# A change to a kernel

A Trainium2 kernel in Tile. Each change is traced through the code before it is run; then its result is given, and at the end why.

## The inputs

From the reference program:

~~~python
D_MODEL = 1024
BATCH = 1
SEQ = 512
DEPTH = 2
D_MIX = D_MODEL
N_HEADS = 8
N_KV_HEADS = 2
HEAD_DIM = 64
D_ATTN = N_HEADS * HEAD_DIM
D_KV = N_KV_HEADS * HEAD_DIM
D_SSM = D_MIX - D_ATTN
SSM_GROUP = 16
N_SSM_GROUPS = D_SSM // SSM_GROUP
SSM_STATE = 64
N_DIR = 2
WINDOW = 128
BLOCK = 128
N_BUCKETS = 32
MAX_DISTANCE = 128
D_FF = 2816
D_IN = D_ATTN + 2 * D_KV + D_SSM
EPS = 1e-6
NEG_INF = -1e30
kernel_name = "hymba_swa_s5_macaron_encoder"
_first_inputs = setup_inputs
_narrow_inputs = setup_inputs
~~~

The reference program's inputs, by name, type and shape:

~~~text
x: float32 [1, 512, 1024]
rel_bias_table: float32 [32, 8]
ffn1_norm: float32 [2, 1024]
ffn1_w_gate: float32 [2, 1024, 2816]
ffn1_w_up: float32 [2, 1024, 2816]
ffn1_w_down: float32 [2, 2816, 1024]
mix_norm: float32 [2, 1024]
w_in: float32 [2, 1024, 1280]
attn_sink: float32 [2, 8]
ssm_a_re: float32 [2, 2, 32, 64]
ssm_a_im: float32 [2, 2, 32, 64]
ssm_log_dt: float32 [2, 2, 32]
ssm_b_re: float32 [2, 2, 32, 64, 16]
ssm_b_im: float32 [2, 2, 32, 64, 16]
ssm_c_re: float32 [2, 2, 32, 16, 64]
ssm_c_im: float32 [2, 2, 32, 16, 64]
ssm_d: float32 [2, 512]
ssm_w_glu: float32 [2, 512, 512]
ssm_b_glu: float32 [2, 512]
attn_out_norm: float32 [2, 512]
ssm_out_norm: float32 [2, 512]
w_out: float32 [2, 1024, 1024]
ffn2_norm: float32 [2, 1024]
ffn2_w_gate: float32 [2, 1024, 2816]
ffn2_w_up: float32 [2, 1024, 2816]
ffn2_w_down: float32 [2, 2816, 1024]
final_norm: float32 [1024]
~~~

## The kernel

This version passes the check below. Parts that the changes do not touch are left out, as marked.

~~~python
import math
import numpy as np
import concourse.bass as bass
import concourse.tile as tile
from concourse import mybir
F32 = mybir.dt.float32
F32R = mybir.dt.float32r
I32 = mybir.dt.int32
AF = mybir.ActivationFunctionType
ALU = mybir.AluOpType
PSUM = bass.MemoryType.PSUM
DRAM = bass.MemoryType.DRAM
P = 128
T = 512
D = 1024
KD = D // P
L = 2
DFF = 2816
NF = DFF // P
FGROUPS = ((0, 8), (8, 7), (15, 7))
NH = 8
G = 32
NC = 64
EPS = 1e-6
NEG = -1e30
GC_FFN1, GC_MIX, GC_ATT, GC_SSM, GC_FFN2, GC_BGLU, GC_L = 0, 8, 16, 20, 24, 32, 36
GC_FIN = GC_L * L
GC_N = GC_FIN + 8
CW = 2048
RAW_N, W_N = 2, 2
TCKW = {"schedule_with_timeline_sim": True}
N_BLK = 16
N_CONST = 640
ORDER = """
# ... lines 35 to 38 left out
POOL_SPLIT = {("u", 0, 0), ("u", 0, 1), ("u", 2, 0), ("q", 0, 0), ("q", 0, 1), ("q", 2, 1), ("glu", 0, 1),
              ("ws", 0, 1), ("ws", 4, 0), ("wa", 0, 1), ("wa", 4, 1)}
POOL_Q = ((2, 1), (3, 1))
ADD_V = ((0, 7), (5, 7))
STARTX = ((0, 1), (1, 1), (2, 2), (4, 2), (6, 2))
def weight_chunks():
    out = []
    for l in range(L):
        for which in (0, 1):
            if which == 1:
                out += [("u", (l, 0), 2048), ("u", (l, 2), 2048), ("kv", (l,), 2048),
                        ("q", (l, 0), 2048), ("q", (l, 2), 2048)]
                out += [("glu", (l,), 2048), ("ws", (l, 0), 2048), ("ws", (l, 4), 2048),
# ... lines 52 to 58 left out
class Emit:
    def __init__(self, nc, tc, I, out, sb, psum, dram):
        self.nc, self.tc, self.I, self.out = nc, tc, I, out
        self.T, self.V, self.S, self.G, self.SP = nc.tensor, nc.vector, nc.scalar, nc.gpsimd, nc.sync
# ... lines 63 to 81 left out
    def slot(self, n=1, r=False):
        best = None
        if n < 4:
            for i, (t, rt, fr) in self.open.items():
                if rt != r:
                    continue
                for s in range(5 - n):
                    w = fr[s:s + n]
                    if None in w:
                        continue
                    k = (max(0, max(w) - self.clock + 12), sum(f is not None for f in fr))
                    if best is None or k < best[0]:
                        best = (k, i, s)
        nfree = [i for i in range(N_BLK) if self.blk_free[i] is not None]
        if best is None or (best[0][0] > 0 and len(nfree) > 3):
            if best is None or nfree:
                assert nfree, ("no free block", n, r, [(rt, fr) for _, rt, fr in self.open.values()])
                i = min(nfree, key=lambda j: self.blk_free[j])
                self.blk_free[i] = None
                self.serial += 1
                t = self.sb.tile([P, 4 * T], F32R if r else F32, tag=f"b{i}", bufs=1, name=f"blk{self.serial}")
                self.open[i] = (t, r, [-100] * 4)
                best = (None, i, 0)
                self.peak = max(self.peak, len(self.open))
        _, i, s = best
        t, _, fr = self.open[i]
        for j in range(s, s + n):
            fr[j] = None
        v = t[:, s * T:(s + n) * T]
        if r:
            v = v.bitcast(F32)
        self.where[id(v)] = (i, s, n, v)
        return v
    def free(self, *ts):
        for t in ts:
            i, s, n, _ = self.where.pop(id(t))
            self.clock += 1
            fr = self.open[i][2]
            for j in range(s, s + n):
                fr[j] = self.clock
            if None not in fr:
                del self.open[i]
                self.blk_free[i] = self.clock
    def bank(self):
        b = min((f, i) for i, f in enumerate(self.bank_free) if f is not None)[1]
        self.bank_free[b] = None
        t = self.PS[:, b, :]
        self.where[id(t)] = (b, t)
        return t
    def bfree(self, *ts):
        for t in ts:
            b, _ = self.where.pop(id(t))
            self.clock += 1
            self.bank_free[b] = self.clock
    def set_bg(self, gen, steps, points):
        self.bg = gen
        self.bg_at, self.bg_n, self.bg_rate = 0, 0, steps / points
    def step(self, n=1):
        if self.bg is None:
            return
        self.bg_n += n
        while self.bg is not None and self.bg_at < self.bg_n * self.bg_rate:
            self.bg_at += 1
            if next(self.bg, self) is self:
                self.bg = None
    def drain(self):
        while self.bg is not None:
            self.step()
    def w_load(self, upto):
        while self.loaded < min(upto, len(self.chunks)):
            i = self.loaded
            n = self.chunks[i][2]
            t = self.sb.tile([P, CW], F32, tag="raw", bufs=RAW_N, name=f"raw{i}")
            src = self.I["w"][self.choff[i]:self.choff[i] + n * P].rearrange("(p c) -> p c", p=P)
            self.SP.dma_start(out=t[:, :n], in_=src)
            self.raw[i] = t
            self.loaded += 1
    def w_split(self, upto):
        while self.split < min(upto, len(self.chunks)):
# ... lines 161 to 164 left out
            hi = self.sb.tile([P, CW], F32R, tag="whi", bufs=W_N, name=f"whi{i}")
            lo = self.sb.tile([P, CW], F32R, tag="wlo", bufs=W_N, name=f"wlo{i}")
            for a in (0, n // 2):
                c = slice(a, a + n // 2)
                self.S.copy(hi[:, c], raw[:, c])
                kind, args, _ = self.chunks[i]
                eng = self.G if (kind, sum(args[1:]), int(a > 0)) in POOL_SPLIT else self.V
                eng.tensor_tensor(out=lo[:, c], in0=raw[:, c], in1=hi[:, c].bitcast(F32), op=ALU.subtract)
            self.wt[i] = (hi[:, :n], lo[:, :n])
            self.split += 1
    def w_next(self, kind):
        i = self.used
        assert self.chunks[i][0] == kind, (self.chunks[i], kind)
        self.used += 1
        self.w_split(i + 2)
        self.w_load(i + 2 + RAW_N)
        return self.wt.pop(i)
    def mm3(self, out, wh, wl, xh, xl, start, stop):
        t = self.T
        t.matmul(out, wh, xh, start=start, stop=False)
        t.matmul(out, wh, xl, start=False, stop=False)
        t.matmul(out, wl, xh, start=False, stop=stop)
    def const(self, n):
        a = self.cpos
        self.cpos += n
        assert self.cpos <= N_CONST
        return self.ctile[:, a:a + n]
    def setup(self, st):
        I, V, S, SP, Gp = self.I, self.V, self.S, self.SP, self.G
        self.cpos = 0
        self.ctile = self.sb.tile([P, N_CONST], F32, name="consts")
        self.xt = self.sb.tile([P, KD, T], F32, name="xtile")
        self.x = [self.xt[:, d] for d in range(KD)]
        self.gains = self.const(GC_N)
        self.ident = self.const(P)
        self.ones = self.const(1)
        self.sink = self.const(L * NH)
# ... lines 202 to 204 left out
        self.bias = self.sb.tile([P, NH, 384], F32, name="biast")
        self.s5d = {}
        S.dma_start(out=self.gains, in_=I["gains"])
        V.memset(self.ones, 1.0)
        S.copy(self.sgn, self.ones)
        V.memset(self.sgn[0:64], 1.0)
        V.memset(self.sgn[64:P], -1.0)
        n = CW // 4
        raw = self.sb.tile([P, CW], F32, tag="raw", bufs=RAW_N, name="raw0")
        hi = self.sb.tile([P, CW], F32R, tag="whi", bufs=W_N, name="whi0")
        lo = self.sb.tile([P, CW], F32R, tag="wlo", bufs=W_N, name="wlo0")
# ... lines 216 to 221 left out
        for j in range(4):
            c = slice(j * n, (j + 1) * n)
            S.copy(hi[:, c], raw[:, c])
            V.tensor_tensor(out=lo[:, c], in0=raw[:, c], in1=hi[:, c].bitcast(F32), op=ALU.subtract)
            for d in (2 * j, 2 * j + 1):
# ... lines 227 to 232 left out
        self.loaded = self.split = 1
        SP.dma_start(out=self.ident, in_=I["ident"])
        SP.dma_start(out=self.sink, in_=bass.AP(I["sink"].tensor, I["sink"].offset, [[0, P], [1, L * NH]]))
        SP.dma_start(out=self.delta, in_=I["delta"])
        SP.dma_start(out=self.dcol, in_=I["dcol"])
    def x_hi(self, d, st):
        if d % 4 == 0:
            st["blk"] += [self.slot(4, True), self.slot(4, True)]
        hi, lo = (x[:, (d % 4) * T:(d % 4 + 1) * T] for x in st["blk"][-2:])
        self.S.activation(hi.bitcast(F32R), self.x[d], AF.Copy, scale=self.gains[:, st["g"] + d:st["g"] + d + 1])
        st["h"].append((hi, lo))
    def x_lo(self, d, st):
        hi, lo = st["h"][d]
        self.V.scalar_tensor_tensor(lo.bitcast(F32R), self.x[d], self.gains[:, st["g"] + d:st["g"] + d + 1], hi,
                                    op0=ALU.mult, op1=ALU.subtract)
    def x_sq(self, d, st):
        sq = self.slot()
        self.S.activation(sq, self.x[d], AF.Square)
        st["sq"].append(sq)
    def x_acc(self, d, st, eng):
        if d:
            acc, sq = st["sq"][0], st["sq"][d]
            eng.tensor_tensor(out=acc, in0=acc, in1=sq, op=ALU.add)
            self.free(sq)
    def x_first(self, d, st):
        if st["h"] is not None:
            self.x_hi(d, st)
        self.x_sq(d, st)
        if st["h"] is None:
            self.S.activation(self.x[d], self.x[d], AF.Copy, scale=self.gains[:, st["g"] + d:st["g"] + d + 1])
    def x_second(self, d, st, eng):
        if st["h"] is not None:
            self.x_lo(d, st)
        self.x_acc(d, st, eng)
    def after(self, st):
        def f(d):
            self.x_first(d, st)
            if d:
                self.x_second(d - 1, st, self.G)
            if d == KD - 1:
                self.x_second(d, st, self.V)
        return f
    def rstd_a(self, acc, n, w=T):
        V = self.V
        b = self.bank()
        c = w // P
        for j in range(c):
# ... lines 280 to 282 left out
        V.tensor_scalar(m, b[:, 0:c], 1.0 / n, EPS, op0=ALU.mult, op1=ALU.add)
        self.bfree(b)
        V.tensor_scalar(y.bitcast(I32), m.bitcast(I32), -0.5, 1597463007.0, op0=ALU.mult, op1=ALU.add)
        for _ in range(3):
# ... lines 287 to 290 left out
    def rstd_b(self, s, w=T):
        b = self.bank()
        for j in range(w // P):
            self.T.transpose(b[:, j * P:(j + 1) * P], s[:, 4 + j:5 + j].to_broadcast([P, P]), self.ident)
        self.free(s)
        R = self.slot()
        self.S.copy(R[:, 0:w], b[:, 0:w])
        self.bfree(b)
        return R
    def ffn(self, st, after, tail=None):
        V, S = self.V, self.S
        h = st["h"]
        R = None
        for f0, nf in FGROUPS:
            act = []
            for f in range(f0, f0 + nf):
                wh, wl = self.w_next("gu")
                pg, pu = self.bank(), self.bank()
                def mm(ps, half, ks):
                    for k in ks:
                        c = (half * KD + k) * P
                        self.mm3(ps, wh[:, c:c + P], wl[:, c:c + P], h[k][0].bitcast(F32R), h[k][1].bitcast(F32R),
                                 k == 0, k == KD - 1)
                if f == 0:
# ... lines 315 to 317 left out
                    R = self.rstd_b(dg)
                    self.free(st["sq"][0])
                    mm(pg, 0, (KD - 1,))
                    mm(pu, 1, (KD - 1,))
                else:
                    mm(pg, 0, range(KD))
                    self.step()
                    mm(pu, 1, range(KD))
                s = self.slot()
                V.tensor_tensor(out=s, in0=pg, in1=R, op=ALU.mult)
                self.bfree(pg)
                S.activation(s, s, AF.Silu)
                V.tensor_tensor(out=s, in0=pu, in1=s, op=ALU.mult)
                self.bfree(pu)
                hi, lo = self.slot(1, True), self.slot(1, True)
                S.copy(hi.bitcast(F32R), s)
                V.tensor_tensor(out=lo.bitcast(F32R), in0=s, in1=hi, op=ALU.subtract)
                self.free(s)
# ... lines 336 to 340 left out
            for dp in range(4):
# ... lines 342 to 345 left out
                for dd in range(2):
                    d = 2 * dp + dd
                    ps = self.bank()
                    for j in range(nf):
                        c = (dd * nf + j) * P
# ... lines 351 to 353 left out
                    V.scalar_tensor_tensor(t, ps, 0.5, R, op0=ALU.mult, op1=ALU.mult)
                    self.bfree(ps)
                    (V if last else self.G).tensor_tensor(out=self.x[d], in0=self.x[d], in1=t, op=ALU.add)
                    self.free(t)
                    if last:
# ... lines 359 to 363 left out
    def bias_steps(self):
        I, V = self.I, self.V
# ... lines 366 to 373 left out
        yield
        b = self.bank()
        self.T.matmul(b[0:8, 0:511], tab[0:32], oh[0:32, 0:511], start=True, stop=True)
        yield
        V.tensor_tensor(out=mk[0:8, 0:511], in0=b[0:8, 0:511], in1=mk[0:8, 0:511], op=ALU.add)
        self.bfree(b)
        yield
        W = 511
        bd = self.dram.tile([NH, W], F32, name="biasd")
        rep = self.dram.tile([NH, P, W], F32, name="biasrep")
# ... lines 384 to 391 left out
    def cmul(self, eng, o, a, b, t, conj=False):
        M, A, B = ALU.mult, ALU.add, ALU.subtract
        if conj:
            A, B = B, A
        eng.tensor_tensor(out=o[0], in0=a[0], in1=b[0], op=M)
        eng.tensor_tensor(out=t, in0=a[1], in1=b[1], op=M)
        eng.tensor_tensor(out=o[0], in0=o[0], in1=t, op=B)
        eng.tensor_tensor(out=o[1], in0=a[0], in1=b[1], op=M)
        eng.tensor_tensor(out=t, in0=a[1], in1=b[0], op=M)
        eng.tensor_tensor(out=o[1], in0=o[1], in1=t, op=A)
    def exp_parts(self, x, w, R):
        V = self.V
        k, r, p, k2 = R(w), R(w), R(w), R(w)
        magic = 12582912.0
        V.tensor_scalar(k, x, 1.4426950408889634, magic, op0=ALU.mult, op1=ALU.add)
# ... lines 407 to 417 left out
        V.tensor_scalar(k2.bitcast(I32), k, 127.0, 8388608.0, op0=ALU.add, op1=ALU.mult)
        yield
        return p, k2
    def sincos(self, th, w, R):
        V = self.V
# ... lines 423 to 433 left out
        V.tensor_scalar(r, r, 0.5, None, op0=ALU.mult)
        yield
        V.tensor_tensor(out=z, in0=r, in1=r, op=ALU.mult)
# ... lines 437 to 442 left out
        V.scalar_tensor_tensor(s, s, 1.0, r, op0=ALU.add, op1=ALU.mult)
# ... lines 444 to 447 left out
        V.scalar_tensor_tensor(c, c, 1.0, s, op0=ALU.add, op1=ALU.mult)
        V.tensor_scalar(c, c, 2.0, None, op0=ALU.mult)
# ... lines 450 to 452 left out
    def s5_steps(self, l):
        V, S, Gp, SP, TE, dr = self.V, self.S, self.G, self.SP, self.T, self.dram
        ed = dr.tile([4, P, 2, 1024], F32, name=f"ed{l}")
        fd = dr.tile([4, P, 2, 1024], F32, name=f"fd{l}")
        td = dr.tile([P, G, P], F32, name=f"td{l}")
        tb = dr.tile([4, P, 3, T], F32, name=f"tb{l}")
        kd = dr.tile([16, 2, G, 144], F32, name=f"kd{l}")
        self.s5d[l] = (ed, fd, td, tb)
        sm = self.slot(4)
        pos = [0]
        def R(w=G):
            pos[0] += w
            assert pos[0] <= 4 * T
            return sm[:, pos[0] - w:pos[0]]
        par = R(3 * G)
        are, aim, ldt = (par[:, i * G:(i + 1) * G] for i in range(3))
# ... lines 469 to 476 left out
        V.scalar_tensor_tensor(dt, em, 1.0, k2, op0=ALU.add, op1=ALU.mult)
        ea, th = R(), R(2 * G)
        V.tensor_tensor(out=ea, in0=dt, in1=are, op=ALU.mult)
        V.tensor_tensor(out=th[:, 0:G], in0=dt, in1=aim, op=ALU.mult)
# ... lines 481 to 484 left out
        V.scalar_tensor_tensor(mag, em, 1.0, k2, op0=ALU.add, op1=ALU.mult)
        V.tensor_tensor(out=em, in0=em, in1=k2, op=ALU.mult)
# ... lines 487 to 497 left out
        V.tensor_tensor(out=pwv[:, 1, 1], in0=mag, in1=s1, op=ALU.mult)
        nr, den, t, kre, kim = R(), R(), R(), R(), R()
        V.scalar_tensor_tensor(nr, v1, 1.0, em1, op0=ALU.add, op1=ALU.mult)
        V.tensor_tensor(out=nr, in0=nr, in1=v1, op=ALU.add)
        yield
        ni = pwv[:, 1, 1]
        V.tensor_tensor(out=den, in0=are, in1=are, op=ALU.mult)
        V.tensor_tensor(out=t, in0=aim, in1=aim, op=ALU.mult)
        V.tensor_tensor(out=den, in0=den, in1=t, op=ALU.add)
        V.reciprocal(den, den)
        yield
        self.cmul(V, (kre, kim), (are, aim), (nr, ni), t, conj=True)
        V.tensor_tensor(out=kre, in0=kre, in1=den, op=ALU.mult)
        V.tensor_tensor(out=kim, in0=kim, in1=den, op=ALU.mult)
        yield
        tmp = self.slot()
        def pwr(a, n):
            return pwv[:, 0, a:a + n], pwv[:, 1, a:a + n]
        for a, n in ((1, 1), (2, 2), (4, 4)):
            m = tuple(x.to_broadcast([P, n, G]) for x in pwr(a, 1))
            self.cmul(V, pwr(a + 1, n), m, pwr(1, n), tmp[:, 0:n * G].rearrange("p (n g) -> p n g", n=n))
            yield
# ... lines 520 to 531 left out
        def g16(x):
            return x.rearrange("p (g h) -> p g h", h=16)
        def gb(x):
            return x.rearrange("p (g o) -> p g o", o=1).to_broadcast([P, G, 16])
        bb = self.slot(4)
        bbr, bbi, bpr, bpi = (bb[:, i * T:(i + 1) * T] for i in range(4))
        self.cmul(V, (g16(bbr), g16(bbi)), (gb(kre), gb(kim)), (g16(Br), g16(Bi)), g16(tmp))
        yield
        self.cmul(V, (g16(bpr), g16(bpi)), (gb(cph), gb(sph)), (g16(bbr), g16(bbi)), g16(tmp), conj=True)
# ... lines 541 to 545 left out
        V.tensor_tensor(out=rho, in0=mag, in1=mag, op=ALU.mult)
        V.tensor_tensor(out=rho, in0=rho, in1=rho, op=ALU.mult)
        V.tensor_tensor(out=rho, in0=rho, in1=rho, op=ALU.mult)
        ss = R()
        V.tensor_scalar(ss, sph, self.sgn, None, op0=ALU.mult)
# ... lines 551 to 568 left out
        for hf in range(2):
# ... lines 570 to 572 left out
            def col(x, n):
                return x[:, gs].rearrange("p (g o) -> p g o", o=1).to_broadcast([P, 16, n])
            Gp.memset(cv[:, :, 0:1], 1.0)
            Gp.memset(sv[:, :, 0:1], 0.0)
            S.copy(rv, col(rho, NC))
            Gp.memset(rv[lo, :, 0:1], 0.0)
            Gp.memset(rv[hi, :, NC - 1:NC], 0.0)
# ... lines 580 to 592 left out
            yield
        self.free(sm)
        pad = self.slot(4)
        padv = pad.rearrange("p (r g d h) -> p r g d h", r=2, g=G, d=2)
# ... lines 597 to 604 left out
        for u in range(9):
            if u < 8:
                g0 = u * 4
                def mat(x):
                    return x[:, g0 * 16:g0 * 16 + 64].rearrange("p (g o h) -> p g o h", g=4, o=1).to_broadcast([P, 4, 8, 16])
                def pwo(x, r):
                    return x[:, r, :, g0:g0 + 4].rearrange("p n (g o) -> p g n o", o=1).to_broadcast([P, 4, 8, 16])
                def full(x):
                    return x.rearrange("p (g n h) -> p g n h", g=4, n=8)
                fr, fi, er, ei, t = (self.slot() for _ in range(5))
                M = ALU.mult
# ... lines 616 to 623 left out
            if pend is not None:
                v, fr0, fi0, er0, ei0 = pend
                q, h2 = v // 2, v % 2
                b = self.bank()
                for r, x in ((0, fr0), (1, fi0)):
                    for i in range(4):
                        g = v * 4 + i
                        TE.matmul(b[32 * i:32 * i + 32, 0:P], padv[:, r, g].rearrange("p d h -> p (d h)"),
                                  x[:, i * P:(i + 1) * P], start=(r == 0), stop=(r == 1),
                                  tile_position=(0, 32 * i))
                for r, x in ((0, Cr), (1, Ci)):
                    for i in range(4):
                        g = v * 4 + i
                        w = bb[:, r * T + g * 16:r * T + g * 16 + 32]
                        TE.matmul(b[32 * i:32 * i + 32, P:P + 16], w, x[:, g * 16:g * 16 + 16],
                                  start=(r == 0), stop=(r == 1), tile_position=(0, 32 * i))
                kv = ks[:, v * 144:(v + 1) * 144]
                V.scalar_tensor_tensor(kv[:, 0:16], self.delta, self.dcol[:, l * 8 + v:l * 8 + v + 1], b[:, P:P + 16],
                                       op0=ALU.mult, op1=ALU.add)
                S.copy(kv[:, 16:144], b[:, 0:P])
                self.bfree(b)
                yield
                for r, (x, y) in enumerate(((er0, fr0), (ei0, fi0))):
                    b = self.bank()
                    for i in range(4):
                        TE.transpose(b[:, i * P:(i + 1) * P], x[:, i * P:(i + 1) * P], self.ident)
                    S.copy(x, b)
                    self.bfree(b)
                    SP.dma_start(out=fd[q, :, r, h2 * T:(h2 + 1) * T], in_=y)
                    yield
                    SP.dma_start(out=ed[q, :, r, h2 * T:(h2 + 1) * T], in_=x)
                self.free(fr0, fi0, er0, ei0)
            pend = (u, fr, fi, er, ei) if u < 8 else None
        yield
        for i in range(4):
# ... lines 659 to 668 left out
        self.free(Cr, Ci, pe, pf, bb, pad, ks)
    def proj(self, w, m, h, bank):
        wh, wl = w
        for k in range(KD):
            c = (m * KD + k) * P
            self.mm3(bank, wh[:, c:c + P], wl[:, c:c + P], h[k][0].bitcast(F32R), h[k][1].bitcast(F32R),
                     k == 0, k == KD - 1)
    def mixer(self, l, st, after):
        V, S, Gp, SP, TE, I = self.V, self.S, self.G, self.SP, self.T, self.I
        h = st["h"]
        M, A, B = ALU.mult, ALU.add, ALU.subtract
        ed, fd, td, tb = self.s5d[l]
        gl = l * GC_L
        ud = self.dram.tile([4, P, T], F32, name=f"ud{l}")
        U = [self.slot() for _ in range(4)]
        R = None
        def u_out(m, ps):
            t = self.slot()
            V.tensor_tensor(out=t.rearrange("p (j c) -> p j c", j=8), in0=ps.rearrange("p (c j) -> p j c", j=8),
                            in1=R.rearrange("p (c j) -> p j c", j=8), op=M)
            self.bfree(ps)
            SP.dma_start(out=ud[m], in_=t)
            self.free(t)
        def u_in(m):
            src = ud[m].rearrange("(g h) (j c) -> j h g c", h=16, j=8)
            for j in range(8):
                SP.dma_start(out=U[m][j * 16:(j + 1) * 16].rearrange("h (g c) -> h g c", c=NC), in_=src[j])
        w = self.w_next("u")
        pu = [self.bank(), self.bank()]
        def part(ps, m, ks):
            for k in ks:
                c = (m * KD + k) * P
                self.mm3(ps, w[0][:, c:c + P], w[1][:, c:c + P], h[k][0].bitcast(F32R), h[k][1].bitcast(F32R),
                         k == 0, k == KD - 1)
        part(pu[0], 0, range(KD - 1))
        dg = self.rstd_a(st["sq"][0], D)
        part(pu[1], 1, range(KD - 1))
        R = self.rstd_b(dg)
        self.free(st["sq"][0])
        part(pu[0], 0, (KD - 1,))
        part(pu[1], 1, (KD - 1,))
        u_out(0, pu[0])
        u_out(1, pu[1])
        tabs, Y = {}, {}
        def s_load(q):
            E, tt = [[self.slot(), self.slot()] for _ in range(2)], [self.slot() for _ in range(3)]
            for r in range(2):
                for j in range(2):
                    SP.dma_start(out=E[r][j], in_=ed[q, :, r, j * T:(j + 1) * T])
            for r in range(3):
                SP.dma_start(out=tt[r], in_=tb[q, :, r])
            tabs[q] = [E, tt]
        def s_load2(q):
            F, TT = [[self.slot(), self.slot()] for _ in range(2)], [self.slot(), self.slot()]
            for r in range(2):
                for j in range(2):
                    SP.dma_start(out=F[r][j], in_=fd[q, :, r, j * T:(j + 1) * T])
            for j in range(2):
                g = q * 8 + j * 4
                SP.dma_start(out=TT[j].rearrange("p (g c) -> p g c", c=P), in_=td[:, g:g + 4])
            tabs[q] += [F, TT]
        def s_in(q):
            E, tt = tabs[q]
            co, si = tt[0:2]
            v = []
            for r in range(2):
                b = self.bank()
                for g in range(8):
                    for a in (0, 64):
                        TE.matmul(b[a:a + 64, g * NC:(g + 1) * NC], E[r][g // 4][:, g % 4 * P + a:g % 4 * P + a + 64],
                                  U[q][:, g * NC:(g + 1) * NC], start=True, stop=True, tile_position=(0, a))
                v.append(b)
            self.free(*E[0], *E[1])
            s = [self.slot() for _ in range(4)]
            V.tensor_tensor(out=s[0], in0=v[0], in1=co, op=M)
            V.tensor_tensor(out=s[2], in0=v[0], in1=si, op=M)
            self.bfree(v[0])
            V.tensor_tensor(out=s[1], in0=v[1], in1=si, op=M)
            Gp.tensor_tensor(out=s[0], in0=s[0], in1=s[1], op=A)
            V.tensor_tensor(out=s[3], in0=v[1], in1=co, op=M)
            self.bfree(v[1])
            Gp.tensor_tensor(out=s[2], in0=s[3], in1=s[2], op=B)
            tabs[q].append(s)
        def s_scan(q):
            tt, s = tabs[q][1:3]
            co, si, rho = tt
            lo, hi = slice(0, 64), slice(64, P)
            for i, o in ((0, 1), (2, 3)):
                V.tensor_tensor_scan(s[o][lo, 1:T], rho[lo, 0:T - 1], s[i][lo, 0:T - 1], 0.0, op0=M, op1=A)
                V.tensor_tensor_scan(s[o][hi, 0:T - 1][:, ::-1], rho[hi, 1:T][:, ::-1], s[i][hi, 1:T][:, ::-1], 0.0,
                                     op0=M, op1=A)
                z = s[o].rearrange("p (g c) -> p g c", c=NC)
                V.memset(z[lo, :, 0:1], 0.0)
                V.memset(z[hi, :, NC - 1:NC], 0.0)
            V.tensor_tensor(out=s[0], in0=s[1], in1=co, op=M)
            V.tensor_tensor(out=s[2], in0=s[3], in1=si, op=M)
            Gp.tensor_tensor(out=s[0], in0=s[0], in1=s[2], op=B)
            V.tensor_tensor(out=s[1], in0=s[1], in1=si, op=M)
            V.tensor_tensor(out=s[3], in0=s[3], in1=co, op=M)
            (V if q == 3 else Gp).tensor_tensor(out=s[2], in0=s[1], in1=s[3], op=A)
            self.free(*tt, s[1], s[3])
        def s_out(q):
            s, F, TT = tabs.pop(q)[2:]
            b = self.bank()
            for gp in range(4):
                for i, last in ((0, False), (1, False), (2, True)):
                    for par in range(2):
                        g = 2 * gp + par
                        o = b[par * 64:par * 64 + 64, gp * P:(gp + 1) * P]
                        if i < 2:
                            a, f = s[2 * i][:, g * NC:(g + 1) * NC], F[i][g // 4][:, g % 4 * P:(g % 4 + 1) * P]
                        else:
                            a, f = U[q][:, g * NC:(g + 1) * NC], TT[g // 4][:, g % 4 * P:(g % 4 + 1) * P]
                        TE.matmul(o, a, f, start=(i == 0), stop=last, tile_position=(0, par * 64))
            self.free(*F[0], *F[1], *TT, s[0], s[2], U[q])
            gh = q // 2
            if q % 2 == 0:
                Y[gh] = [self.slot(), self.slot()]
            for jh in range(2):
                o = Y[gh][jh].rearrange("p (j g h) -> p g j h", j=4, g=8)[:, (q % 2) * 4:(q % 2) * 4 + 4]
                S.copy(o, b.rearrange("p (g j h) -> p g j h", g=4, j=8)[:, :, jh * 4:jh * 4 + 4])
            self.bfree(b)
        def u_proj(m):
            if m == 2:
                self.wu = self.w_next("u")
            ps = self.bank()
            self.proj(self.wu, m - 2, h, ps)
            u_out(m, ps)
        ka, kl, vf, vt = [self.slot(1, True), self.slot(1, True)], self.slot(1, True), self.slot(), self.slot()
        hf = (slice(0, 64), slice(64, P))
        def k_proj():
            self.wkv = self.w_next("kv")
            ps = self.bank()
            self.proj(self.wkv, 0, h, ps)
            kf = self.slot()
            V.tensor_tensor(out=kf, in0=ps, in1=R, op=M)
            self.bfree(ps)
            for a in range(2):
                S.copy(ka[a][hf[a]].bitcast(F32R), kf[hf[a]])
                S.copy(ka[a][hf[1 - a]].bitcast(F32R), kf[hf[a]])
                (Gp if a else V).tensor_tensor(out=kl[hf[a]].bitcast(F32R), in0=kf[hf[a]], in1=ka[a][hf[a]], op=B)
            self.free(kf)
        def v_proj():
            ps = self.bank()
            self.proj(self.wkv, 1, h, ps)
            V.tensor_tensor(out=vf, in0=ps, in1=R, op=M)
            self.bfree(ps)
        qs = []
        def q_proj(i):
            if i % 2 == 0:
                self.wq = self.w_next("q")
            ps = self.bank()
            self.proj(self.wq, i % 2, h, ps)
            qf, qa = self.slot(), [self.slot(1, True), self.slot(1, True)]
            V.scalar_tensor_tensor(qf, ps, 0.125, R, op0=M, op1=M)
            self.bfree(ps)
            for a in range(2):
                S.copy(qa[a][hf[a]].bitcast(F32R), qf[hf[a]])
                (Gp if (i, a) in POOL_Q else V).tensor_tensor(out=qa[a][hf[1 - a]].bitcast(F32R), in0=qf[hf[a]], in1=qa[a][hf[a]], op=B)
            self.free(qf)
            qs.append(qa)
            if i == 3:
                self.free(*st["blk"], R)
        def v_fin():
            b = self.bank()
            for j in range(4):
                TE.transpose(b[:, j * P:(j + 1) * P], vf[:, j * P:(j + 1) * P], self.ident)
            S.copy(vt, b)
            self.bfree(b)
            self.free(vf)
        ga = self.gains[:, gl + GC_ATT:gl + GC_ATT + 4]
        at = {}
        acc_a = self.slot()
        abuf = []
        def a_scores(n, kv):
            k0, k1 = max(0, n - 1), min(4, n + 2)
            nk, bo = (k1 - k0) * P, (k0 - n + 1) * P
            if kv == 0:
                at[n] = {"sm": self.slot(), "p": {}, "k": (k0, k1)}
            sm = at[n]["sm"]
            c4 = slice(kv * 4, kv * 4 + 4)
            m, ng, den, t = sm[:, 0:8], sm[:, 8:16], sm[:, 16:24], sm[:, 24:32]
            r = slice(kv * 64, kv * 64 + 64)
            pp = self.slot(4)
            for i in range(4):
                hd = kv * 4 + i
                b = self.bank()
                ts, ks = slice(n * P, (n + 1) * P), slice(k0 * P, k1 * P)
                TE.matmul(b[:, 0:nk], qs[i][kv][:, ts].bitcast(F32R), ka[kv][:, ks].bitcast(F32R), start=True, stop=False)
                TE.matmul(b[:, 0:nk], qs[i][kv][r, ts].bitcast(F32R), kl[r, ks].bitcast(F32R), start=False, stop=True)
                p = pp[:, i * T:i * T + nk]
                V.tensor_tensor_reduce(out=p, in0=b[:, 0:nk], in1=self.bias[:, hd, bo:bo + nk], op0=A, op1=ALU.max,
                                       scale=1.0, scalar=self.sink[:, l * NH + hd:l * NH + hd + 1], accum_out=m[:, hd:hd + 1])
                self.bfree(b)
            V.tensor_scalar(ng[:, c4], m[:, c4], -1.0, None, op0=M)
            V.tensor_tensor(out=t[:, c4], in0=self.sink[:, l * NH + kv * 4:l * NH + kv * 4 + 4], in1=m[:, c4], op=B)
            for i in range(4):
                hd = kv * 4 + i
                S.activation(pp[:, i * T:i * T + nk], pp[:, i * T:i * T + nk], AF.Exp, bias=ng[:, hd:hd + 1], accum_out=den[:, hd:hd + 1])
            S.activation(t[:, c4], t[:, c4], AF.Exp)
            at[n]["p"][kv] = pp
        def a_norm(n, kv):
            k0, k1 = at[n]["k"]
            nk = (k1 - k0) * P
            sm = at[n]["sm"]
            c4 = slice(kv * 4, kv * 4 + 4)
            den, t = sm[:, 16:24], sm[:, 24:32]
            V.tensor_tensor(out=den[:, c4], in0=den[:, c4], in1=t[:, c4], op=A)
            V.reciprocal(den[:, c4], den[:, c4])
            for i in range(4):
                hd = kv * 4 + i
                p = at[n]["p"][kv][:, i * T:i * T + nk]
                V.tensor_scalar(p, p, den[:, hd:hd + 1], None, op0=M)
        def a_out(n, kv):
            k0, k1 = at[n]["k"]
            pp = at[n]["p"].pop(kv)
            for kb in range(k0, k1):
                b = self.bank()
                for i in range(4):
                    TE.transpose(b[:, i * P:(i + 1) * P], pp[:, i * T + (kb - k0) * P:i * T + (kb - k0 + 1) * P], self.ident)
                pt = self.slot()
                if kb % 2:
                    V.tensor_copy(pt, b)
                else:
                    S.copy(pt, b)
                self.bfree(b)
                at[n].setdefault(kv, []).append(pt)
            self.free(pp)
        def a_pv(n):
            k0, k1 = at[n]["k"]
            o = self.bank()
            for kb in range(k0, k1):
                for kv in range(2):
                    TE.matmul(o[kv * 64:kv * 64 + 64], vt[:, kb * P + kv * 64:kb * P + kv * 64 + 64], at[n][kv][kb - k0],
                              start=kb == k0, stop=kb == k1 - 1, tile_position=(0, kv * 64))
            for kv in range(2):
                self.free(*at[n][kv])
            if not abuf:
                abuf.extend([self.slot(4, True), self.slot(4, True)])
            cs = slice(n * T, (n + 1) * T)
            f, q = self.slot(), self.slot()
            V.tensor_tensor(out=f.rearrange("p (i t) -> p i t", i=4), in0=o.rearrange("p (i t) -> p i t", i=4),
                            in1=ga.rearrange("p (i o) -> p i o", o=1).to_broadcast([P, 4, P]), op=M)
            S.copy(abuf[0][:, cs].bitcast(F32R), f)
            S.activation(q, o, AF.Square)
            self.bfree(o)
            V.tensor_tensor(out=abuf[1][:, cs].bitcast(F32R), in0=f, in1=abuf[0][:, cs], op=B)
            eng = V if n == 3 else Gp
            eng.tensor_tensor(out=q[:, 0:256], in0=q[:, 0:256], in1=q[:, 256:512], op=A)
            eng.tensor_tensor(out=acc_a[:, n * P:(n + 1) * P], in0=q[:, 0:P], in1=q[:, P:2 * P], op=A)
            self.free(f, q, at[n]["sm"])
        z = [None] * 4
        def y_turn(gh):
            zf = [self.slot(), self.slot()]
            for jh in range(2):
                b = self.bank()
                for j in range(4):
                    TE.transpose(b[:, j * P:(j + 1) * P], Y[gh][jh][:, j * P:(j + 1) * P], self.ident)
                bv = b.rearrange("p (j a c) -> p a j c", j=4, a=2)
                for par in range(2):
                    S.activation(zf[par].rearrange("p (c j) -> p j c", j=8)[:, jh * 4:jh * 4 + 4], bv[:, par],
                                 AF.Gelu_apprx_tanh)
                self.bfree(b)
            self.free(*Y[gh])
            for par in range(2):
                zh, zl = self.slot(1, True), self.slot(1, True)
                S.copy(zh.bitcast(F32R), zf[par])
                V.tensor_tensor(out=zl.bitcast(F32R), in0=zf[par], in1=zh, op=B)
                z[gh * 2 + par] = (zf[par], zh, zl)
        def wout(kind, acts, d):
            if d % 4 == 0:
                self.wo = self.w_next(kind)
            wh, wl = self.wo
            ps = self.bank()
            for k in range(4):
                c = (d % 4 * 4 + k) * P
                self.mm3(ps, wh[:, c:c + P], wl[:, c:c + P], acts[k][0], acts[k][1], k == 0, k == 3)
            return ps
        def wout_fin(ps, d, Rx, fin):
            t = self.slot()
            V.tensor_tensor(out=t, in0=ps, in1=Rx, op=M)
            self.bfree(ps)
            (V if d in ADD_V[int(fin)] else Gp).tensor_tensor(out=self.x[d], in0=self.x[d], in1=t, op=A)
            self.free(t)
            if fin:
                after(d)
        acts_s = []
        ss = {}
        def glu_fin(m, s):
            gs = self.gains[:, gl + GC_SSM + m:gl + GC_SSM + m + 1]
            q, zh, zl = self.slot(), self.slot(1, True), self.slot(1, True)
            S.activation(zh.bitcast(F32R), s, AF.Copy, scale=gs)
            S.activation(q, s, AF.Square)
            V.scalar_tensor_tensor(zl.bitcast(F32R), s, gs, zh, op0=M, op1=B)
            self.free(s)
            acts_s.append((zh, zl))
            if m == 0:
                ss["acc"] = q
            else:
                (V if m == 1 else Gp).tensor_tensor(out=ss["acc"], in0=ss["acc"], in1=q, op=A)
                self.free(q)
        def glu():
            sg = []
            wh, wl = self.w_next("glu")
            pg = [self.bank() for _ in range(4)]
            for m in range(4):
                for k in range(4):
                    c = (m * 4 + k) * P
                    self.mm3(pg[m], wh[:, c:c + P], wl[:, c:c + P], z[k][1].bitcast(F32R), z[k][2].bitcast(F32R),
                             k == 0, k == 3)
            for a in z:
                self.free(a[1], a[2])
            for m in range(4):
                s = self.slot()
                S.activation(s, pg[m], AF.Sigmoid, bias=self.gains[:, gl + GC_BGLU + m:gl + GC_BGLU + m + 1])
                self.bfree(pg[m])
                V.tensor_tensor(out=s, in0=s, in1=z[m][0], op=M)
                self.free(z[m][0])
                sg.append(s)
                if m:
                    glu_fin(m - 1, sg[m - 1])
            glu_fin(3, sg[3])
        def s_norm_a():
            ss["dg"] = self.rstd_a(ss["acc"], 512)
        def s_norm_b():
            ss["R"] = self.rstd_b(ss["dg"])
            self.free(ss["acc"])
        def ws(d):
            acts = [(a.bitcast(F32R), b.bitcast(F32R)) for a, b in acts_s]
            wout_fin(wout("ws", acts, d), d, ss["R"], False)
        def norm_ws(d):
            if d == 0:
                s_norm_b()
            ws(d)
        units = [(n, kv) for n in range(4) for kv in range(2)]
        steps = {"pu": u_proj, "ui": u_in, "k": lambda _: k_proj(), "v": lambda _: v_proj(), "vt": lambda _: v_fin(),
                 "l": s_load, "L": s_load2, "q": q_proj, "si": s_in, "sc": s_scan, "so": s_out,
                 "as": lambda i: a_scores(*units[i]), "an": lambda i: a_norm(*units[i]),
                 "ao": lambda i: a_out(*units[i]), "pv": a_pv, "yt": y_turn, "glu": lambda _: glu(),
                 "sn": lambda _: s_norm_a(), "ws": norm_ws}
        for x in ORDER:
            n = x.rstrip("0123456789")
            steps[n](int(x[len(n):] or 0))
        for x in qs:
            self.free(*x)
        self.free(*ka, kl, vt)
        for a in acts_s:
            self.free(*a)
        self.free(ss["R"])
        acts_a = [tuple(x.rearrange("p (n i t) -> p n i t", n=4, i=4)[:, :, i].bitcast(F32R) for x in abuf)
                  for i in range(4)]
        pend = [wout("wa", acts_a, 0)]
        dg = self.rstd_a(acc_a, 512)
        pend += [wout("wa", acts_a, d) for d in (1, 2)]
        Ra = self.rstd_b(dg)
        self.free(acc_a)
        for d in range(KD):
            if d >= 3:
                pend.append(wout("wa", acts_a, d))
            wout_fin(pend[d], d, Ra, True)
        self.free(*abuf, Ra)
    def final(self, st):
        V, S, Gp = self.V, self.S, self.G
        H = T // 2
        def f(wh, wl, act, R):
            acc = st["sq"][0]
            nf = len(act)
            ps = [self.bank(), self.bank()]
            self.x_second(5, st, Gp)
            def products(th, dd):
                cs = slice(th * H, th * H + H)
                for j in range(nf):
                    c = (dd * nf + j) * P
                    self.mm3(ps[dd][:, cs], wh[:, c:c + P], wl[:, c:c + P], act[j][0][:, cs].bitcast(F32R),
                             act[j][1][:, cs].bitcast(F32R), j == 0, j == nf - 1)
            def add(th, dd, eng):
                cs = slice(th * H, th * H + H)
                x = self.x[6 + dd][:, cs]
                t = self.slot()
                V.scalar_tensor_tensor(t[:, 0:H], ps[dd][:, cs], 0.5, R[:, cs], op0=ALU.mult, op1=ALU.mult)
                V.tensor_tensor(out=x, in0=x, in1=t[:, 0:H], op=ALU.add)
                S.activation(t[:, H:T], x, AF.Square)
                eng.tensor_tensor(out=acc[:, cs], in0=acc[:, cs], in1=t[:, H:T], op=ALU.add)
                g = self.gains[:, st["g"] + 6 + dd:st["g"] + 7 + dd]
                S.activation(x, x, AF.Copy, scale=g)
                self.free(t)
            def store(th, Rn):
                cs = slice(th * H, th * H + H)
                for i in range(4):
                    o = self.slot()
                    (Gp if not th and i < 2 else V).tensor_tensor(
                        out=o.rearrange("p (d t) -> p d t", d=2), in0=self.xt[:, 2 * i:2 * i + 2, cs],
                        in1=Rn[:, 0:H].rearrange("p (o t) -> p o t", o=1).to_broadcast([P, 2, H]), op=ALU.mult)
                    (S if i % 2 else self.SP).dma_start(out=self.out[:, 2 * i:2 * i + 2, cs],
                                                        in_=o.rearrange("p (d t) -> p d t", d=2))
                    self.free(o)
            products(0, 0)
            products(0, 1)
            add(0, 0, Gp)
            add(0, 1, V)
            products(1, 0)
            dg = self.rstd_a(acc[:, 0:H], D, H)
            products(1, 1)
            Rn = self.rstd_b(dg, H)
            add(1, 0, Gp)
            add(1, 1, V)
            dg = self.rstd_a(acc[:, H:T], D, H)
            store(0, Rn)
            Rn = self.rstd_b(dg, H)
            store(1, Rn)
            self.bfree(*ps)
        return f
def emit(nc, tc, I, out, plan=None):
    with tc.tile_pool(name="sb", bufs=1) as sb, tc.tile_pool(name="ps", bufs=1, space=PSUM) as ps, \
            tc.tile_pool(name="dr", bufs=1, space=DRAM) as dr:
        psum = ps.tile([P, 8, T], F32, name="psum")
        e = Emit(nc, tc, I, out, sb, psum, dr)
        plan(e)
        return e
def new_st(g, last=False):
    return {"g": g, "h": None if last else [], "blk": [], "sq": []}
def _tiles(w, cols):
    k = w.shape[0] // P
    m = len(cols) // P
    return w[:, cols].reshape(k, P, m, P).transpose(1, 2, 0, 3)
ATT_ORDER = np.array([[(kv * 4 + i) * 64 + dh for kv in range(2) for dh in range(64)] for i in range(4)]).reshape(-1)
SSM_ORDER = np.array([(((gh * 8 + g8) * 2 + gp) * 16 + h) for gh in range(2) for gp in range(2)
                      for g8 in range(8) for h in range(16)])
def _lay_weights(inp):
    out = []
    ar = np.arange
    for kind, a, n in weight_chunks():
        l = a[0]
        if kind == "gu":
            nm = ("ffn1", "ffn2")[a[1]]
            c = ar(a[2] * P, a[2] * P + P)
            blk = np.concatenate([_tiles(inp[nm + "_w_gate"][l], c), _tiles(inp[nm + "_w_up"][l], c)], axis=1)
        elif kind == "dn":
            nm = ("ffn1", "ffn2")[a[1]]
            f0, nf, dp = a[2:]
            blk = _tiles(inp[nm + "_w_down"][l][f0 * P:(f0 + nf) * P], ar(dp * 256, dp * 256 + 256))
        elif kind == "u":
            blk = _tiles(inp["w_in"][l], 768 + ar(a[1] * P, a[1] * P + 256))
        elif kind == "kv":
            blk = _tiles(inp["w_in"][l], 512 + ar(256))
        elif kind == "q":
            blk = _tiles(inp["w_in"][l], ATT_ORDER[a[1] * P:a[1] * P + 256])
        elif kind == "wa":
            blk = _tiles(inp["w_out"][l][ATT_ORDER], ar(a[1] * P, a[1] * P + 512))
        elif kind == "ws":
            blk = _tiles(inp["w_out"][l][512 + SSM_ORDER], ar(a[1] * P, a[1] * P + 512))
# ... lines 1120 to 1125 left out
def _cols(v):
    return v.reshape(-1, P).T
def _bucket(rel):
    half, exact = 16, 8
    n = np.abs(rel)
    nf = np.maximum(n, 1).astype(np.float32)
    large = exact + (np.log(nf / np.float32(exact)) / np.float32(math.log(128 / exact)) * np.float32(half - exact)).astype(np.int32)
    return np.where(rel > 0, half, 0) + np.where(n < exact, n, np.minimum(large, half - 1))
def lay(inp):
# ... lines 1135 to 1142 left out
    r["gains"] = np.concatenate(g, axis=1)
    r["ident"] = np.eye(P, dtype=np.float32)
    r["sink"] = inp["attn_sink"]
    r["table"] = inp["rel_bias_table"]
# ... lines 1147 to 1149 left out
    r["delta"] = np.tile(np.concatenate([np.eye(16), np.zeros((16, 16))]), (4, 1)).astype(np.float32)
# ... lines 1151 to 1153 left out
    def gp(v):
        return v.transpose(1, 3, 0, 2).reshape(P, L, G)
# ... lines 1156 to 1162 left out
def plan_all(e):
    st = new_st(GC_FFN1)
    e.setup(st)
    for l in range(L):
        def prep():
            if l == 0:
                yield from e.bias_steps()
                yield from e.s5_steps(0)
# ... lines 1171 to 1178 left out
        if l + 1 < L:
            e.set_bg(e.s5_steps(l + 1), 180, 150)
            st = new_st(GC_L * (l + 1) + GC_FFN1)
            e.ffn(s3, e.after(st))
        else:
            st = new_st(GC_FIN, True)
            e.ffn(s3, e.after(st), e.final(st))
_NAMES = ["w", "xt", "gains", "ident", "sink", "table", "onehot", "bandmask", "delta", "dcol", "s5p", "s5bc"]
def kernel(**inputs):
    import concourse.bacc as _bacc
    from concourse.bass_utils import run_bass_kernel_spmd as _run
    arrays = lay(inputs)
    nc = _bacc.Bacc("TRN2", target_bir_lowering=False, num_devices=1)
    aps = {n: nc.dram_tensor(n, arrays[n].shape, F32, kind="ExternalInput").ap() for n in _NAMES}
    out = nc.dram_tensor("out_0", (P, KD, T), F32, kind="ExternalOutput").ap()
    with tile.TileContext(nc, **TCKW) as tc:
        emit(nc, tc, aps, out, plan=plan_all)
    r = _run(nc, [arrays], core_ids=[0])
    o = np.asarray(r.results[0]["out_0"])
    return np.ascontiguousarray(o.transpose(1, 0, 2).reshape(D, T).T).reshape(1, T, D)
~~~

## The check

Each version is built for the chip and then run in the instruction-level simulator with its race detector on. The run must end, and the outputs must be finite and agree with the reference within bounds. A version can fail by a data race, a semaphore race, a deadlock, NaN or inf, wrong values, a read of memory that it has not written, or a refusal by the build. The simulator fills memory that was never written with NaN and refuses most reads of bytes that still belong to an earlier tile. Tile gives a tile its slot at its first write; tiles of one tag take their slots in the order in which the code first writes them, while other ready work may be reordered; a deadlock over slots is found when the kernel is built.

## Change 1, to the kernel above

~~~diff
--- before.py
+++ after.py
@@ -868,17 +868,11 @@
             S.activation(t[:, c4], t[:, c4], AF.Exp)
             at[n]["p"][kv] = pp
         def a_norm(n, kv):
-            k0, k1 = at[n]["k"]
-            nk = (k1 - k0) * P
             sm = at[n]["sm"]
             c4 = slice(kv * 4, kv * 4 + 4)
             den, t = sm[:, 16:24], sm[:, 24:32]
             V.tensor_tensor(out=den[:, c4], in0=den[:, c4], in1=t[:, c4], op=A)
             V.reciprocal(den[:, c4], den[:, c4])
-            for i in range(4):
-                hd = kv * 4 + i
-                p = at[n]["p"][kv][:, i * T:i * T + nk]
-                V.tensor_scalar(p, p, den[:, hd:hd + 1], None, op0=M)
         def a_out(n, kv):
             k0, k1 = at[n]["k"]
             pp = at[n]["p"].pop(kv)
@@ -896,6 +890,13 @@
             self.free(pp)
         def a_pv(n):
             k0, k1 = at[n]["k"]
+            db, rd = self.bank(), self.slot()
+            S.copy(rd.rearrange("p (i k c) -> p i k c", i=4, k=2),
+                   at[n]["sm"][:, 16:24].rearrange("p (k i o) -> p i k o", k=2, o=1).to_broadcast([P, 4, 2, 64]))
+            for i in range(4):
+                TE.transpose(db[:, i * P:(i + 1) * P], rd[:, i * P:(i + 1) * P], self.ident)
+            S.copy(rd, db)
+            self.bfree(db)
             o = self.bank()
             for kb in range(k0, k1):
                 for kv in range(2):
@@ -907,16 +908,17 @@
                 abuf.extend([self.slot(4, True), self.slot(4, True)])
             cs = slice(n * T, (n + 1) * T)
             f, q = self.slot(), self.slot()
-            V.tensor_tensor(out=f.rearrange("p (i t) -> p i t", i=4), in0=o.rearrange("p (i t) -> p i t", i=4),
-                            in1=ga.rearrange("p (i o) -> p i o", o=1).to_broadcast([P, 4, P]), op=M)
+            eng = V if n == 3 else Gp
+            V.tensor_tensor(out=rd, in0=o, in1=rd, op=M)
+            self.bfree(o)
+            eng.tensor_tensor(out=f.rearrange("p (i t) -> p i t", i=4), in0=rd.rearrange("p (i t) -> p i t", i=4),
+                              in1=ga.rearrange("p (i o) -> p i o", o=1).to_broadcast([P, 4, P]), op=M)
+            S.activation(q, rd, AF.Square)
             S.copy(abuf[0][:, cs].bitcast(F32R), f)
-            S.activation(q, o, AF.Square)
-            self.bfree(o)
             V.tensor_tensor(out=abuf[1][:, cs].bitcast(F32R), in0=f, in1=abuf[0][:, cs], op=B)
-            eng = V if n == 3 else Gp
             eng.tensor_tensor(out=q[:, 0:256], in0=q[:, 0:256], in1=q[:, 256:512], op=A)
             eng.tensor_tensor(out=acc_a[:, n * P:(n + 1) * P], in0=q[:, 0:P], in1=q[:, P:2 * P], op=A)
-            self.free(f, q, at[n]["sm"])
+            self.free(f, q, rd, at[n]["sm"])
         z = [None] * 4
         def y_turn(gh):
             zf = [self.slot(), self.slot()]
~~~

### Trace

1. The diff, hunk by hunk.
 - `a_norm`: drops `k0, k1`, `nk` and the loop of four `V.tensor_scalar(p, p, den...)`. It keeps the add and reciprocal on `sm[:, 16:24]`.
 - `a_pv`, first hunk: takes a bank `db` and a slot `rd`. ScalarE copies a broadcast of `sm[:, 16:24]` into `rd`, four transposes go into `db`, `S.copy(rd, db)` follows, and `db` is freed.
 - `a_pv`, second hunk: `rd = o * rd` on V, `bfree(o)`, `f = rd * ga` on `eng` (Gp for n 0 to 2, V for n 3), and Square now reads `rd`. `eng` is defined earlier, and `rd` joins the final `free`.

2. `a_norm` removal. Does anything still need normalised `p`? `a_out` transposes `pp` into `pt`, and `a_pv` multiplies `vt` by `pt`. The sum over keys is linear, so dividing by the denominator afterwards gives the same number for each (token, head). `pp` keeps exp(score - max), whose values are at most 1, so size is no issue. Unwritten key columns: for n=0, k0=0 and k1=2, so nk=256; for n=1, nk=384; for n=3, k0=2, k1=4, nk=256. `a_out` reads `(kb - k0) * P` up to nk only, and the Exp wrote all of it. The removed V writes take with them a V to PE dependency; the transposes now depend on the ScalarE Exp writes to `pp`, which Tile tracks. This closes.

3. Who writes `sm[:, 16:24]` before `a_pv`? `accum_out=den[:, hd:hd + 1]` in `a_scores` writes columns 16 to 23 across kv 0 and 1, and `a_norm(n, kv)` takes the reciprocal of four columns each. `a_pv(n)` pops through `at[n][kv]`, which `a_out` fills for both kv. The contents of `ORDER` are left out, so whether every `an` step precedes its `pv` is not visible. The earlier code needed `an` before `ao`, because `a_out` pops `p[kv]` that `a_norm` indexed, and `ao` before `pv`. With the same order, `an` still comes before `pv`. This holds.

4. The layout wanted in `rd`. Scores have the token on the partition. Column `kv*4 + i` of `den` is head (kv, i). `o[kv*64 + dh, i*P + t]` is the product. A transpose of `rd[:, i*P:(i+1)*P]` puts row (k, c) with k*64+c at partition k*64+c of `db[:, i*P + t]`. So `rd[t, i, k, c]` must hold 1/den[t, k*4 + i], and the output view `"p (i k c) -> p i k c", i=4, k=2` is [128, 4, 2, 64], with c = 512 / 8 = 64. The output side is right.

5. The source of that copy: `at[n]["sm"][:, 16:24].rearrange("p (k i o) -> p k i o", k=2, o=1).to_broadcast([P, 4, 2, 64])`. Does its shape fit? Eight columns with k=2 and o=1 give i=4. The right side of the pattern keeps the order k, i, o, so the view is [128, 2, 4, 1], with steps 4, 1 and 1. It is then asked to become [128, 4, 2, 64]. Dim by dim: 128 to 128 is equal; 2 to 4 is neither equal nor a stretch of a size-1 dim; 4 to 2 is the same kind of mismatch; 1 to 64 is a legal stretch. The needed order would be i before k, and the pattern does not swap them.

6. How do the other broadcasts in the code behave? `pwr(a, 1)` gives [P, 1, G], taken to [P, n, G]. `gb` gives [P, G, 1], taken to [P, G, 16]. `ga.rearrange("p (i o) -> p i o", o=1)` is [P, 4, 1], taken to [P, 4, P]. `Rn` is [P, 1, H], taken to [P, 2, H]. In each, every dim is equal or of size 1 before. The new operand is the only one that turns 2 into 4 and 4 into 2. A broadcast by definition cannot shrink 4 to 2, so the trace-time call has no valid result.

7. What would follow if the call merely rewrote counts? The pattern would become step 4 count 4, step 1 count 2, step 0 count 64. For (i, k) it would read column 16 + 4*i + k: (0,0) reads 16, (0,1) reads 17, (3,1) reads 29. Head (kv=1, i=0) should read 20 and would read 17; columns 24 to 29 hold `t`, the sink exponentials. Those are finite and initialised, so the result would be wrong values. A pass would need columns 16 + 4*k + i, which no reading of this expression gives.

8. The remaining places, briefly. `db` and `o` are separate banks from `bank()`, and `db` is fully written, four spans of 128 fp32 columns, before `S.copy(rd, db)`. `V.tensor_tensor(out=rd, in0=o, in1=rd)` has one PSUM input, within the limit the Trainium skill states for VectorE in its PSUM page, and its in-place stream is index for index. `bfree(o)` comes after the only reader of `o`.

9. The GpSimd multiply reads `rd` and `ga` and writes `f`, all SBUF. The same skill page bars GpSimd from PSUM, and moving the normalisation through `rd` respects that. Square reads `rd` after V wrote it, on another engine, which Tile orders by its access history. `free(f, q, rd, ...)` comes after all uses. One extra slot is live inside `a_pv`; a full block table would show as the `no free block` assertion, and the initial fill depends on the left-out `ORDER`, so that is not settled here.

10. Weighing. The shape conflict in step 5 lies on the first `a_pv` call and does not depend on a schedule. It is met while the kernel is traced, before any instruction runs. The most likely forecast is a refusal at the build. Were the call lenient, wrong denominators would make the values wrong, so a pass is very unlikely.

Verdict before the run: the build refuses it (chance of passing: 4 in 100).

### Result

The version passed the check. It also gave the right result on a Trainium2 chip.

## Why change 1 passed

A near version was refused by the build:

~~~text
AssertionError: matmul: the stationary operand (lhsT) lowers to [[2048, 128], [4, 2], [0, 64]], which must be a [K, M] pattern with exactly one free dimension (got 3 dims including the partition dim); slice or rearrange lhsT so its free dims merge (the compiler back end: "RHS AP can only have one free dimension")
  line 1087, in emit: plan(e)
  line 1179, in plan_all: e.mixer(l, s2, e.after(s3))
  line 1012, in mixer: steps[n](int(x[len(n):] or 0))
  line 896, in a_pv: TE.transpose(db[:, i * P:(i + 1) * P], den[:, i].to_broadcast([P, 2, 64]), self.ident)
~~~

From that version to this one:

~~~diff
--- before.py
+++ after.py
@@ -892,7 +892,8 @@
             k0, k1 = at[n]["k"]
             db, rd = self.bank(), self.slot()
-            den = at[n]["sm"][:, 16:24].rearrange("p (k i o) -> p i k o", k=2, o=1)
+            S.copy(rd.rearrange("p (i k c) -> p i k c", i=4, k=2),
+                   at[n]["sm"][:, 16:24].rearrange("p (k i o) -> p i k o", k=2, o=1).to_broadcast([P, 4, 2, 64]))
             for i in range(4):
-                TE.transpose(db[:, i * P:(i + 1) * P], den[:, i].to_broadcast([P, 2, 64]), self.ident)
+                TE.transpose(db[:, i * P:(i + 1) * P], rd[:, i * P:(i + 1) * P], self.ident)
             S.copy(rd, db)
             self.bfree(db)
~~~

`a_pv` is most fragile at the transposes that spread each token's reciprocal over partitions. Their input must be a matrix of 128 partitions by 128 columns, holding head (k, i) repeated 64 times.

The near version passed `den[:, i].to_broadcast([P, 2, 64])`. The message gives its pattern as `[[2048, 128], [4, 2], [0, 64]]`: k steps by 4, the repeat steps by 0, and the two do not merge. It states the rule: the stationary operand must have "exactly one free dimension". The passing version lets ScalarE write the broadcast into `rd` and transposes `rd[:, i * P:(i + 1) * P]`, one contiguous run. `rstd_b` transposes a broadcast directly, but of a single column to `[P, P]`, so it has one free dimension.

The values are right too. `"p (k i o) -> p i k o"` gives [128, 4, 2, 1], which `to_broadcast([P, 4, 2, 64])` only stretches at the end. Entry (i, k) reads column 16 + 4k + i, matching `hd = kv * 4 + i`, and row k*64+c of `db` matches `o[kv * 64:kv * 64 + 64]`. The sum over keys is linear, so scaling after it is sound. The V multiply has one PSUM input, and GpSimd reads only SBUF. Tile orders the reuse of `rd`.

The trace in hindsight. Step 5 went wrong: it quoted the pattern as ending in `p k i o`, while the change prints `"p (k i o) -> p i k o"`. It then said "the pattern does not swap them". The pattern swaps exactly those two, so the shape is [128, 4, 2, 1] and no dimension shrinks. Rereading the right side of the arrow would have shown it before the run.

Steps 6, 7 and 10 inherit the error: the operand is not the exception step 6 calls it, and the columns 17 and 29 of step 7 are never read for (0, 1) and (3, 1), which read 20 and 23.

Step 8 calls `db` and `o` separate banks. The code frees `db` before `o = self.bank()`, so they may share one; `bank()` takes the oldest freed first, and Tile's access tracking would order a reuse. Step 3 says that `a_pv` pops through `at[n][kv]`; it only indexes it, and the `pop` is in `a_out`, which changes nothing in the order. No step asked whether the transpose input lowers to one free dimension, the question the near version failed.

To carry over. When a broadcast operand feeds a transpose, copy the rearrange pattern exactly, write out its [step, count] pairs, and check that the stationary operand keeps one free dimension.
